# A change to a kernel

A Trainium2 kernel in raw Bass. Each change is traced through the code before it is run; then its result is given, and at the end why.

## The inputs

From the reference program:

~~~python
D_MODEL = 1024
BATCH = 1
SEQ = 512
DEPTH = 1
GRID_W = 64
CTX_LEN = 256
MIX_WIDTH = D_MODEL
HG_WIDTH = MIX_WIDTH // 2
HG_HEADS = 4
HG_KDIM = 128
HG_KEYS = HG_HEADS * HG_KDIM
HG_VDIM = HG_WIDTH // HG_HEADS
SC_WIDTH = MIX_WIDTH - HG_WIDTH
CONV_W = 3
CHUNK = 32
N_EXPERTS = 16
EC_CAPACITY = 2
EXPERT_DFF = 2 * D_MODEL
N_MOD = 6
EPS = 1e-6
IN_COLS = 3 * HG_KEYS + 2 * HG_WIDTH + 3 * SC_WIDTH
D_MIX = D_MODEL
HEAD_DIM = 64
RWKV_HEADS = 6
D_RWKV = RWKV_HEADS * HEAD_DIM
DECAY_LORA = 64
AAA_LORA = 64
GATE_LORA = 128
RWKV_LNX_EPS = 64e-5
MOBA_HEADS = 6
D_MOBA = MOBA_HEADS * HEAD_DIM
MOBA_BLOCK = 256
MOBA_TOPK = 3
MOBA_QCHUNK = 32
GMLP_GROUPS = 4
D_GMLP = GMLP_GROUPS * HEAD_DIM
GMLP_CHUNK = 128
D_FF = ((8 * D_MODEL // 3 + 255) // 256) * 256
NORM_EPS = 1e-6
A_COLS = 3 * D_RWKV + DECAY_LORA + AAA_LORA + GATE_LORA
B_COLS = 3 * D_MOBA
C_COLS = 2 * D_GMLP
D_IN = A_COLS + B_COLS + C_COLS
_first_inputs = second_inputs
_narrow_inputs = second_inputs
def setup_inputs(seed=0):
    out = dict(first_inputs(seed))
    for name, value in second_inputs(seed + 1).items():
        if name != "x":
            out[name + "_2"] = value
    for name, value in third_inputs(seed + 2).items():
        if name != "x":
            out[name + "_3"] = value
    return out
def setup_inputs(seed=0):
    import zlib
    import numpy as np
    out = dict(_drawn_inputs(seed))
    spreads = {}
    factors = {}
    for name, (base, spread) in spreads.items():
        noise = np.random.default_rng([zlib.crc32(name.encode()), seed]).standard_normal(out[name].shape)
        drawn = base * np.exp(spread * noise) if base else spread * noise
        out[name] = jnp.asarray(drawn.astype(out[name].dtype))
    for name, factor in factors.items():
        out[name] = (out[name] * factor).astype(out[name].dtype)
    return out
~~~

## The kernel

This version passes the check below. Parts that the changes do not touch are left out, as marked.

~~~python
from contextlib import ExitStack
import numpy as np
import concourse.bass as bass
from concourse import mybir
F32 = mybir.dt.float32
U32 = mybir.dt.uint32
I32 = mybir.dt.int32
ALU = mybir.AluOpType
ACT = mybir.ActivationFunctionType
AX = mybir.AxisListType
P = 128
D = 1024
T = 512
TC = 256
KD = D // P
TT = T // P
# ... lines 17 to 20 left out
EXPERTS = 16
CAP = 2 * T // EXPERTS
# ... lines 23 to 31 left out
WT = 32
RING = 3
EXP_CHUNKS = 3 * D * DFF1 // (P * P * WT)
# ... lines 35 to 63 left out
CHUNK0, BANK0 = {}, {}
_c = _b = 0
for _name, _f, _k, _banks in PRODUCTS:
    CHUNK0[_name], BANK0[_name] = _c, _b
    _c += -(-_f * _k // WT)
    _b += _banks
NCHUNKS = _c
EXP_START = CHUNK0["experts"]
EXP_END = EXP_START + EXPERTS * EXP_CHUNKS
EXP_RING = 6
LENT0 = CHUNK0["wout2"] - 1
LENT1 = CHUNK0["wout2"] + 1
def slot_use(g):
    held = lambda slot: EXP_START // RING + (slot < EXP_START % RING)
    if g < EXP_START:
# ... lines 79 to 91 stand in the diff
    places, chunk, at = {}, 0, 0
    for p in range(4):
        for b, (_, n) in enumerate(deep_blocks(k_tiles)):
            if at + 4 * n > WT:
                chunk, at = chunk + 1, 0
            places[p, b] = chunk, at
            at += 4 * n
# ... lines 99 to 108 left out
CONSTANTS = [
    ("ident", 128), ("ones", 128), ("ones64", 128), ("lt", 128), ("le", 128), ("future", 128),
    ("swap", 128), ("eps", 4), ("invf", 1), ("sgn", 1),
    ("blk_le", 128), ("blk_ge", 128), ("iota", 512), ("reset", 512), ("tok", 4), ("own16", 16),
# ... lines 113 to 115 left out
    at, out = 0, {}
# ... lines 117 to 136 left out
def three_blocks(nc, x_in, ctx_in, vec_in, const_in, levels_in, pos_in, w_in, out):
    with ExitStack() as stack:
        S = Semaphores(nc, stack)
        sb = lambda name, shape, dt=F32: stack.enter_context(nc.sbuf_tensor(name, shape, dt))
        ring = sb("ring", [P, RING, WT, P])
        X = sb("X", [P, KD, T])
        H = sb("H", [P, KD, T])
        A = sb("A", [P, ARENA, T])
# ... lines 145 to 147 left out
        PS = stack.enter_context(nc.psum_tensor("PS", [P, 8, T], F32))
        def vcol(name, j, n=1):
            return vec[:, VOFF[name][0] + j:VOFF[name][0] + j + n]
        def ccol(name, j=0, n=1):
            return con[:, COFF[name][0] + j:COFF[name][0] + j + n]
        ident, ones, ones64 = ccol("ident", 0, P), ccol("ones", 0, P), ccol("ones64", 0, P)
# ... lines 154 to 164 left out
        GATES = small[:, 256:332].rearrange("p (t e) -> p t e", t=TT)
        AFF = GATES[:, :, 1:1 + EXPERTS]
        TOPV = small[0:EXPERTS, 332:340]
        PLACE = small[:, 340:412].rearrange("p (t e) -> p t e", t=TT)
        RSTD1, ROUTE0 = small[:, 412:416], small[:, 416:432]
        PAIR = small[:, 432:434]
        SHIFT_D, SHIFT_C = small[0:EXPERTS, 434:450], small[0:EXPERTS, 450:451]
        def drained(eng, name, f):
            g = BANK0[name] + f
            eng.wait_ge(S[f"drained{g % 4}"], g // 4 + 1)
        def all_drained(eng, name, banks):
            for f in range(max(0, banks - 4), banks):
                drained(eng, name, f)
        def product_ready(eng, name, f):
            g = BANK0[name] + f
            eng.wait_ge(S["product"], g + 1)
            return PS[:, g % 4, :], S[f"drained{g % 4}"]
        def open_bank(name, f):
            g = BANK0[name] + f
            if g >= 4:
                nc.tensor.wait_ge(S[f"drained{g % 4}"], bank_uses(name, f))
            return PS[:, g % 4, :]
        def bank_uses(name, f):
            return (BANK0[name] + f) // 4
# ... lines 189 to 200 stand in the diff
                chunk_loaded(nc.tensor, g)
            v = slot_view(slot_use(g)[0])[:, n % WT:n % WT + wide, :]
            return v.rearrange("p a b -> p (a b)") if wide > 1 else v[:, 0, :]
        def products(name, fs, k_tiles, moving, out_width=T, tile0=0):
            begun = False
            for f in fs:
                bank = open_bank(name, f)
                for k in range(k_tiles):
# ... lines 209 to 212 left out
                    if begun and k < k_tiles - 1:
                        mm.then_inc(S["chunk_used"], 1)
                        begun = False
                mm.then_inc(S["product"], 1)
        def products_loop(name, moving, rounds, f0=0, k_tiles=8):
            per = WT // k_tiles
            assert (RING * per) % 4 == 0 and f0 % per == 0
            with nc.tensor.Fori(0, rounds) as i:
                for s in range(RING):
                    g = CHUNK0[name] + f0 // per + s
                    slot, uses = slot_use(g)
                    nc.tensor.wait_ge(S[f"loaded{slot}"], i * 16 + 16 * uses)
                    for j in range(per):
                        f = f0 + s * per + j
                        b = (BANK0[name] + f) % 4
                        nc.tensor.wait_ge(S[f"drained{b}"], i * (RING * per // 4) + bank_uses(name, f))
                        for k in range(k_tiles):
                            mm = nc.tensor.matmul(PS[:, b, :], ring[:, slot, j * k_tiles + k, :], moving(k),
                                                  start=k == 0, stop=k == k_tiles - 1)
                            if j == k == 0:
                                mm.then_inc(S["chunk_used"], 1)
                        mm.then_inc(S["product"], 1)
        def first_products(pe, name, raw, sums, norm_at=4):
            base = S.next("pe", "raw", 8) - 8
            banks = [open_bank(name, f) for f in range(4)]
            for k in range(8):
                pe.wait_ge(S["raw"], base + k + 1)
                for f in range(4):
                    mm = nc.tensor.matmul(banks[f], weight_tile(name, 8 * f + k), raw(k), start=k == 0, stop=k == 7)
                    if k == f == 0:
                        mm.then_inc(S["chunk_used"], 1)
                    if k == 7:
                        mm.then_inc(S["product"], 1)
# ... lines 246 to 249 left out
        def products_as_ready(pe, name, moving, signal):
            banks = [open_bank(name, f) for f in range(4)]
            for k in range(8):
                pe.wait_ge(S[signal], k + 1)
                for f in range(4):
                    mm = nc.tensor.matmul(banks[f], weight_tile(name, 8 * f + k), moving(k), start=k == 0, stop=k == 7)
                    if k == f == 0:
                        mm.then_inc(S["chunk_used"], 1)
                    if k == 7:
                        mm.then_inc(S["product"], 1)
# ... lines 260 to 267 left out
        def first_products_by_halves(pe, name, raw, mean1):
            base = S.next("pe", "raw", 16) - 16
            banks = [open_bank(name, f) for f in range(4)]
            for h in range(2):
                for k in range(8):
                    pe.wait_ge(S["raw"], base + 8 * h + k + 1)
                    for f in range(4):
                        mm = nc.tensor.matmul(banks[f][:, half_of(h)], weight_tile(name, 8 * f + k),
                                              raw(k)[:, half_of(h)], start=k == 0, stop=k == 7)
                        if h == k == f == 0:
                            mm.then_inc(S["chunk_used"], 1)
                        if h == 1 and k == 7:
                            mm.then_inc(S["product"], 1)
                    if h == 0 and k == 1:
                        mean1()
                    if h == 1 and k == 2:
                        pe.wait_ge(S["sumsq"], S.next("pe", "sumsq"))
                        nc.tensor.matmul(PS[:, 5, :], mean, H[:, 0, :], start=True, stop=True).then_inc(S["mean"], 1)
# ... lines 286 to 293 left out
        def products_by_halves(pe, name, k_tiles, moving, sq, f0=0):
            products(name, range(f0, 7), k_tiles, moving, tile0=f0 * k_tiles)
            for h in range(2):
                for k in range(k_tiles):
# ... lines 298 to 300 left out
                    if n % WT == 0 and h == (k > 0):
                        mm.then_inc(S["chunk_used"], 1)
                    if h and k == 3:
                        half_mean(pe, 0, sq)
                mm.then_inc(S["last"], 1)
        def other_products(name, moving, nf):
            rounds = (nf - 4) // (RING * WT // 8)
# ... lines 308 to 315 left out
        FAST, at = {}, 0
# ... lines 317 to 330 left out
        def fast_products(pe, name, between=None):
            u0, pairs, (T1, T2, T3, T4), S_, _ = FAST[name]
            base_t, base_h = S.next("pe", "tsum", 4) - 4, S.next("pe", "h_ready", 8) - 8
            for p in range(pairs):
# ... lines 335 to 345 left out
                def product(n, w, x, more=False):
# ... lines 347 to 443 left out
        DEEP = {}
# ... lines 445 to 476 left out
        def deep_summed(name, p, what, b):
            nb = len(DEEP[name]["blocks"])
            before = sum(4 * 7 * len(d["blocks"]) + len(d["blocks"]) for d in DEEP.values() if d["n"] < DEEP[name]["n"])
# ... lines 480 to 483 left out
        def deep_weights(name, p, b):
            chunk, at = DEEP[name]["places"][p, b]
# ... lines 486 to 498 left out
        def deep_products(pe, name):
# ... lines 500 to 502 left out
            def product(p, prod, b, w, x):
# ... lines 504 to 555 left out
        def deep_mean(pe, name, h):
            d = DEEP[name]
            acc, _, last = d["sq"]
# ... lines 559 to 657 left out
        def deep_act(act, name):
# ... lines 659 to 673 left out
            nc.scalar.activation(d["sq"][1][:, 0:TC], H[:, 6, 0:TC], ACT.Square).then_inc(S["deep_sq"], 1)
# ... lines 675 to 680 left out
        def link(eng, engine, ins):
            ins.then_inc(S[f"{engine}_step"], 1)
            eng.wait_ge(S[f"{engine}_step"], S.next(engine, f"{engine}_step"))
        def norm_squares(act, src, sq, n):
            for k in range(n):
                nc.scalar.activation(sq(k), src(k), ACT.Square).then_inc(S["squared"], 1)
        def norm_sum(pe, sq, n, bank, stat=None):
# ... lines 688 to 691 left out
        def norm_power(act, bank, r, width, eps_col=None, scale=None):
# ... lines 693 to 699 left out
        HC = A[:, 38:42, :].rearrange("p a t -> p (a t)").rearrange("p (k t) -> p k t", t=TC)
        CX = A[:, 42:46, :].rearrange("p a t -> p (a t)").rearrange("p (k t) -> p k t", t=TC)
        MROW = lambda n: A[:, 49, n % 4 * P:(n % 4 + 1) * P]
        RX, RC = a(46), A[:, 47, 0:TC]
# ... lines 704 to 712 left out
        def first_sync(sp):
            def load(g, i=None, step=0):
                slot = slot_use(g)[0]
                src = w_in[g] if i is None else w_in[i * step + g]
                sp.dma_start(slot_view(slot), src.rearrange("p (a b) -> p a b", b=P)).then_inc(S[f"loaded{slot}"], 16)
            v1, c1 = VOFF["norm_ffn"][0], COFF["blk_le"][0]
            sp.dma_start(vec[:, 0:v1], vec_in[:, 0:v1]).then_inc(S["c2_in"], 16)
            load(0)
            sp.dma_start(con[:, 0:c1], const_in[:, 0:c1]).then_inc(S["con_in"], 16)
            sp.dma_start(X[:, :, :], x_in).then_inc(S["x_in"], 16)
            load(1)
            sp.dma_start(CX, ctx_in).then_inc(S["ctx_in"], 16)
            load(2)
            for g in range(RING, EXP_START):
                sp.wait_ge(S["chunk_used"], g - RING + 2)
                load(g)
# ... lines 729 to 743 stand in the diff
                    sp.wait_ge(S["att_heads"], HEADS2)
                else:
                    sp.wait_ge(S["chunk_used"], g - RING + 3)
                if g == CHUNK0["wout2"]:
                    sp.wait_ge(S["gmlp_dve"], 5)
                load(g)
            first = LENT1 + 2
            rounds = (NCHUNKS - first) // RING
            with sp.Fori(0, rounds) as i:
                for n in range(RING):
                    sp.wait_ge(S["chunk_used"], i * RING + (first + n - RING + 3))
                    load(first + n, i, RING)
            for g in range(first + rounds * RING, NCHUNKS):
                sp.wait_ge(S["chunk_used"], g - RING + 3)
                load(g)
        def first_tensor(pe):
            pe.wait_ge(S["act_once"], SILU_DONE)
            for n in range(8):
# ... lines 762 to 768 left out
                if n == 1:
                    norm_sum(pe, lambda k: H[:, k, :], 8, PS[:, 5, :])
# ... lines 771 to 775 left out
            for n, f in enumerate(ORDER1):
# ... lines 777 to 779 left out
                for k in range(8):
# ... lines 781 to 784 left out
                    if (n * 8 + k) % WT == 0:
                        mm.then_inc(S["chunk_used"], 1)
                    if k == 7:
                        mm.then_inc(S["product"], 1)
                    if both:
                        mc = nc.tensor.matmul(bank_c[:, 0:TC], w, HC[:, k, :], start=k == 0, stop=k == 7)
                if both:
                    mc.then_inc(S["product"], 1)
# ... lines 793 to 829 left out
                    nc.tensor.matmul(banks[f], weight_tile("wout1", 8 * f + k), A[:, k, :], start=k == 0, stop=False)
            pe.wait_ge(S["mixed1"], HEADS1)
            for f in range(3):
                for k in (3, 7):
                    mm = nc.tensor.matmul(banks[f], weight_tile("wout1", 8 * f + k), A[:, k, :], start=False, stop=k == 7)
                    if k == 7:
                        mm.then_inc(S["product"], 1)
                    elif f == 0:
                        mm.then_inc(S["chunk_used"], 1)
# ... lines 839 to 843 left out
            def tokens_first(k):
# ... lines 845 to 847 left out
                mm.then_inc(S["product"], 1)
            for f in range(3, 8):
                products("wout1", [f], 8, lambda k: A[:, k, :], tile0=8 * f)
# ... lines 851 to 870 left out
            for tt in range(TT):
                mm = nc.tensor.transpose(PS[:, 7, tt * EXPERTS:(tt + 1) * EXPERTS], LRAW[:, tt * P:(tt + 1) * P],
                                         ident[0:EXPERTS, 0:EXPERTS])
# ... lines 874 to 877 left out
            for tt in range(TT):
                mm = nc.tensor.transpose(PS[0:EXPERTS, 7, tt * P:(tt + 1) * P], AFF[:, tt, :], ident)
# ... lines 880 to 892 left out
            for tt in range(TT):
                mm = nc.tensor.transpose(PS[:, 7, tt * EXPERTS:(tt + 1) * EXPERTS], PLACED[:, tt * P:(tt + 1) * P],
                                         ident[0:EXPERTS, 0:EXPERTS])
            mm.then_inc(S["routed_pe"], 1)
            all_drained(pe, "tok1", 8)
            pe.wait_ge(S["pick"], 1)
            for k in range(8):
# ... lines 900 to 906 stand in the diff
        ST = (a(36), a(37), a(43), a(44))
        SC = lambda h, d: a(ZF + 4 * d + h)
        VT = lambda h: a(I1 + h)
        CTOK = (a(51), a(52))
        TOTAL = (small[:, 220:236], small[:, 236:252])
        OSUM, ORR = small[:, 192:196], small[:, 196:200]
        by_tile = lambda v: v.rearrange("p (a b) -> p a b", b=P)
        late_dest = lambda i: a(dest1(LATE1[i // 2][i % 2]))
        late_index = lambda f: next(2 * c + pair.index(f) for c, pair in enumerate(LATE1) if f in pair)
# ... lines 916 to 922 left out
        def ada_unit(pe, n, bank, name, tile0):
            for k in range(8):
                for half in range(2):
                    mm = nc.tensor.matmul(PS[64 * half:64 * half + 2, bank, 0:P], SILU_C[:, k, :],
                                          weight_tile(name, tile0 + 2 * k + half), start=k == 0, stop=k == 7)
                    if (tile0 + 2 * k + half) % WT == 0:
                        mm.then_inc(S["chunk_used"], 1)
            mm.then_inc(S["ada"], 1)
        def ada_turn(pe, n, bank, col=P):
# ... lines 932 to 945 left out
        def ada_mod_dve(dve, n0, units, bank, col=P):
# ... lines 947 to 954 left out
        def late_product(pe, c, j, ks):
            for k in ks:
# ... lines 957 to 965 left out
                if j == k == 0:
                    mm.then_inc(S["chunk_used"], 1)
# ... lines 968 to 977 left out
        def linear_attention_tensor(pe):
# ... lines 979 to 1034 left out
            for u in range(8):
                h, d = u // 2, u % 2
                last = u == 7
# ... lines 1038 to 1129 left out
        def running_sums_dve(dve, u):
# ... lines 1131 to 1142 left out
            dve.sem_inc(S["cum"], 1)
# ... lines 1144 to 1152 left out
        def linear_attention_dve(dve):
# ... lines 1154 to 1160 left out
            def states(u, g):
# ... lines 1162 to 1167 left out
                for m in range(4 * g, 4 * g + 4):
# ... lines 1169 to 1175 left out
                    if m % 4 == 2:
                        v.then_inc(S["sgroup"], 1)
                        dve.wait_ge(S["sgroup"], 4 * u + g + 1)
                        if g == 3:
                            dve.sem_inc(S["kv_used"], 1)
# ... lines 1181 to 1195 left out
            turn = 1
            for u in range(8):
                h, d = u // 2, u % 2
                last = u == 7
# ... lines 1200 to 1221 left out
                if last:
# ... lines 1223 to 1225 left out
                if d == 0 and h:
                    turn += 1
                    output_done(h - 1, turn)
                if d == 1 and h + 1 < HEADS1:
                    turn += 1
                    values_dve(dve, h + 1, turn)
                if not last:
# ... lines 1233 to 1239 left out
            output_done(HEADS1 - 1, 8)
            dve.wait_ge(S["mod"], mods(19))
            link(dve, "dve", nc.vector.scalar_tensor_tensor(GF, MOD[:, 32:40, 0], 1.0, vcol("norm_ffn", 0, 8),
                                                            ALU.add, ALU.mult))
        HTOK = A[:, 0:8, :].rearrange("p (a b) t -> p a (b t)", a=TT)
        SQ1, SQ_SUM = (A[:, 8, :], A[:, 9, :], A[:, 16, :]), A[:, 10, :]
        PICK = A[:, 11, :].rearrange("p (a s) -> p a s", a=TT)
# ... lines 1247 to 1261 stand in the diff
                if first and tt == 0:
# ... lines 1263 to 1348 stand in the diff
            with act.Fori(0, EXPERTS // 2) as i:
                for b in range(2):
                    at = lambda per, n: i * (2 * per) + (b * per + n)
                    def turned(c):
                        act.wait_ge(S["hid_turned"], at(4, c + 5))
                        if c == 0:
                            act.wait_ge(S["chunk_used"], expert_chunks(i, EXP_CHUNKS * b))
                        nc.scalar.activation(HT[:, 4 * c:4 * c + 4, :].rearrange("p a b -> p (a b)"),
                                             PS[:, 4 + c % 2, 0:4 * CAP], ACT.Copy).then_inc(S["turned_out"], 1)
                    for c in range(4):
                        act.wait_ge(S["chunk_used"], expert_chunks(i, EXP_CHUNKS * b + 2 * c + 2))
                        act.wait_ge(S["hid"], at(4, c + 1))
                        nc.scalar.activation(SG[c % 2], PS[0:CAP, c % 2, :], ACT.Silu).then_inc(S["silu"], 1)
                        if c:
                            turned(c - 1)
                    turned(3)
                act.wait_ge(S["gath"], i * 2 + 4)
                gathered_act(act)
        def gathered_act(act):
            for k in range(8):
                v = nc.scalar.activation(XS[:, k, :], PS[:, 2 + k // 4, k % 4 * P:(k % 4 + 1) * P], ACT.Identity,
# ... lines 1370 to 1377 stand in the diff
            slots = ccol("iota", 1, CAP)
            nc.vector.tensor_tensor(PICK.rearrange("p a (e s) -> p a e s", e=2), at.unsqueeze(3).to_broadcast([P, TT, 2, CAP]),
                                    slots.unsqueeze(1).unsqueeze(1).to_broadcast([P, TT, 2, CAP]), ALU.is_equal
# ... lines 1381 to 1414 stand in the diff
            act.wait_ge(S["x_in"], 16)
            norm_squares(act, lambda k: X[:, k, :], lambda k: H[:, k, :], 8)
            act.wait_ge(S["con_in"], 16)
            norm_power(act, PS[:, 5, :], RX, D)
            act.wait_ge(S["ctx_in"], 16)
            norm_squares(act, lambda k: CX[:, k, :], lambda k: HC[:, k, :], 8)
# ... lines 1421 to 1423 left out
            nc.scalar.activation(OMLB, LB, ACT.Identity, scale=-1.0, bias=ccol("ones", 0)).then_inc(S["c_act"], 1)
# ... lines 1425 to 1445 left out
            for k in range(8):
                drained(act, "wout1", k)
# ... lines 1448 to 1477 left out
            act.wait_ge(S["gath"], 2)
# ... lines 1479 to 1491 left out
        def first_dve(dve):
            for n in range(6):
                ada_rows_dve(dve, n, n % 2)
                if n in (3, 5):
                    dst, src, r = (H, X, RX) if n == 3 else (HC, CX, RC)
# ... lines 1497 to 1563 left out
            for k in range(8):
# ... lines 1565 to 1569 left out
                drained(dve, "wout1", k)
                nc.vector.tensor_scalar(H[:, k, :], X[:, k, :], GF[:, k:k + 1], None, ALU.mult).then_inc(S["gained"], 1)
# ... lines 1572 to 1596 left out
            link(dve, "dve", nc.vector.tensor_copy(AFT[0], PS[0:EXPERTS, 7, :]))
            for r in range(CAP // 8):
                link(dve, "dve", nc.vector.max(TOPV, AFT[r % 2]))
                link(dve, "dve", nc.vector.match_replace(AFT[1 - r % 2], TOPV, AFT[r % 2], -1.0))
            link(dve, "dve", nc.vector.tensor_scalar(TAKEN, AFT[0], 0.0, None, ALU.is_lt))
            link(dve, "dve", nc.vector.tensor_tensor_scan(PLACED, ccol("onerow", 0, T)[0:EXPERTS, :], TAKEN, 0.0,
                                                          ALU.mult, ALU.add))
            nc.vector.tensor_tensor(PLACED, PLACED, TAKEN, ALU.mult).then_inc(S["routed_dve"], 1)
            dve.wait_ge(S["routed_pe"], 5)
# ... lines 1606 to 1618 stand in the diff
        LEVELS = con[:, COFF["blk_le"][0]:COFF["blk_le"][0] + 2 * INV_LEVELS * P]
        level = lambda n, turned: LEVELS[:, (turned * INV_LEVELS + n) * P:(turned * INV_LEVELS + n + 1) * P]
        as_tiles = lambda v: v.rearrange("p (a b) -> p a b", b=P)
        def pre_norm_half(act, h, ks, gain, raw):
            for k in ks:
                act.wait_ge(S["x_new"], S.next("act", "x_new"))
                nc.scalar.activation(raw(k)[:, half_of(h)], X[:, k, half_of(h)], ACT.Identity, scale=vcol(gain, k)
                                     ).then_inc(S["raw"], 1)
                nc.scalar.activation(H[:, k, half_of(h)], X[:, k, half_of(h)], ACT.Square).then_inc(S["xsq"], 1)
        def normed_input(pe):
            base, waited = S.next("pe", "h_ready", 8) - 8, set()
            def tile(k):
# ... lines 1631 to 1633 left out
                return H[:, k, :]
# ... lines 1635 to 1650 left out
        def pre_norm_dve(dve, raw, fast=None):
# ... lines 1652 to 1656 left out
            for k in range(8):
                nc.vector.tensor_tensor(H[:, k, :], raw(k), R2, ALU.mult).then_inc(S["h_ready"], 1)
# ... lines 1659 to 1662 left out
        def post_norm_dve(dve, name, gain, sq):
            for k in range(7):
                bank, done = product_ready(dve, name, k)
                dve.wait_ge(S["msq"], S.next("dve", "msq"))
                nc.vector.tensor_copy(H[:, k, :], bank).then_inc(done, 1)
# ... lines 1668 to 1675 left out
        def scaled_added_dve(dve, h, gain):
            dve.wait_ge(S["rstd"], S.next("dve", "rstd"))
            for k in range(9):
# ... lines 1679 to 1682 left out
                if k:
                    x = X[:, k - 1, half_of(h)]
                    dve.wait_ge(S["scaled"], S.next("dve", "scaled"))
                    nc.vector.tensor_tensor(x, x, H[:, k - 1, half_of(h)], ALU.add).then_inc(S["x_new"], 1)
        def last_half_act(act, h, sq):
            act.wait_ge(S["last"], S.next("act", "last"))
# ... lines 1689 to 1732 left out
        def block1_norms_act(act):
            act.wait_ge(S["c_dve"], 4)
            for k in range(8):
                act.wait_ge(S["comb_out"], 4 * EXPERTS + k + 1)
                nc.scalar.activation(RAW(k), X[:, k, :], ACT.Identity, scale=GAIN12[:, k:k + 1]).then_inc(S["raw"], 1)
                nc.scalar.activation(H[:, k, :], X[:, k, :], ACT.Square).then_inc(S["xsq"], 1)
# ... lines 1739 to 2429 left out
        CQ, CKV, KROPE, GLU_A, GLU_B = 0, 3, 5, 6, 14
        QN, QR, COS, SIN, ANG, NUM = 8, 16, 20, 21, 22, 23
# ... lines 2432 to 2439 left out
        def third_tensor(pe):
# ... lines 2441 to 2446 left out
            def swapped(j):
                src = KROPE if j == 0 else QR + j - 1
# ... lines 2449 to 2460 left out
            for f in range(20, 28):
                half, tt = (f - 20) // TT, (f - 20) % TT
# ... lines 2463 to 2540 left out
        def third_uqkv(f):
            if f < 20:
                return a(QN + f if f < 8 else QR + f - 8 if f < 12 else KN + f - 12)
            half, tt = (f - 20) // TT, (f - 20) % TT
# ... lines 2545 to 2677 left out
def deep_weights_laid(w):
    k, f = w.shape
    tiles = w.reshape(k // P, P, f // P, P).transpose(1, 2, 0, 3)
    places = deep_places(k // P)
    out = np.zeros((max(c for c, _ in places.values()) + 1, P, WT, P), w.dtype)
    for (p, b), (chunk, at) in places.items():
# ... lines 2684 to 2692 left out
def weight_stream(i):
    w_in = i["w_in"][0].reshape(D, -1, P)
# ... lines 2695 to 2700 left out
    for e in range(EXPERTS):
        wide = lambda w: w.reshape(2, 4, P, DFF1 // T, T).transpose(3, 0, 2, 1, 4)
        gate_up = np.stack([wide(i["w_gate"][0, e]), wide(i["w_up"][0, e])], axis=4)
        down = i["w_down"][0, e].reshape(4, 4, P, D).transpose(0, 2, 1, 3).reshape(4, P, WT * P)
        out += [gate_up.reshape(8, P, WT * P), down]
    f = i["w_ffn_in_2"][0]
    half = f.shape[1] // 2
# ... lines 2708 to 2796 left out
~~~

## The check

Each version is built for the chip and then run in the instruction-level simulator with its race detector on. The run must end, and the outputs must be finite and agree with the reference within bounds. A version can fail by a data race, a semaphore race, a deadlock, NaN or inf, wrong values, a read of memory that it has not written, or a refusal by the build. The simulator fills memory that was never written with NaN and refuses most reads of bytes that still belong to an earlier tile.

## Change 1, to the kernel above

~~~diff
--- before.py
+++ after.py
@@ -79,13 +79,19 @@
         return g % RING, g // RING + 1
     if g < EXP_END:
         n = g - EXP_START
-        if n % EXP_RING < RING:
-            return RING + n % EXP_RING, n // EXP_RING + 1
-        slot = (EXP_START + n % EXP_RING) % RING
-        return slot, held(slot) + n // EXP_RING + 1
+        if n in LENT_ONCE:
+            return LENT_ONCE[n], 1
+        m = {4: 3, 6: 4, 7: 5}.get(n, n if n < 3 else n - len(LENT_ONCE))
+        if m % EXP_RING < RING:
+            return RING + m % EXP_RING, m // EXP_RING + 1
+        slot = (EXP_START + m % EXP_RING) % RING
+        return slot, held(slot) + m // EXP_RING + 1
     m = g - EXP_END
-    slot = (EXP_START + m) % RING
-    return slot, held(slot) + EXPERTS * EXP_CHUNKS // EXP_RING + m // RING + 1
+    slot = (EXP_START + 1 + m) % RING
+    last = (EXPERTS * EXP_CHUNKS - len(LENT_ONCE)) // EXP_RING
+    return slot, held(slot) + last + (slot == EXP_START % RING) + m // RING + 1
+LENT_ONCE = {3: 6, 5: 7}
+SCATTERED = (41, 42, 43, 50, 51, 52, 14, 15)
 def deep_blocks(k_tiles):
     return [(k, min(4, (k_tiles - k) // 2)) for k in range(0, k_tiles, 8)]
 def deep_places(k_tiles):
@@ -189,12 +195,27 @@
         def slot_view(slot):
             if slot < RING:
                 return ring[:, slot, :, :]
+            if slot == 7:
+                return H[:, :, :].rearrange("p a t -> p (a t)").rearrange("p (a b) -> p a b", b=P)
             at = 17 + 8 * (slot - RING)
             return A[:, at:at + 8, :].rearrange("p a t -> p (a t)").rearrange("p (a b) -> p a b", b=P)
         def chunk_loaded(eng, g):
             slot, uses = slot_use(g)
             eng.wait_ge(S[f"loaded{slot}"], 16 * uses)
             return slot_view(slot)
+        def expert_tile(slot, n):
+            if slot == 6:
+                return A[:, SCATTERED[n // 4], :]
+            return slot_view(slot)[:, n:n + 4, :].rearrange("p a b -> p (a b)")
+        def expert_chunk_loaded(eng, i, g):
+            slot, uses = slot_use(g)
+            if slot == 6:
+                eng.wait_ge(S["x_in"], 16 + 3 * 16)
+            elif slot == 7:
+                eng.wait_ge(S["ctx_in"], 16 + 16)
+            else:
+                eng.wait_ge(S[f"loaded{slot}"], i * (2 * EXP_CHUNKS // EXP_RING * 16) + 16 * uses)
+            return slot
         def weight_tile(name, n, wide=1):
             g = CHUNK0[name] + n // WT
             if n % WT == 0:
@@ -729,15 +750,36 @@
                 if g == CHUNK0["win1"]:
                     sp.dma_start(vec[:, v1:], vec_in[:, v1:]).then_inc(S["inputs"], 16)
                     sp.dma_start(con[:, c1:], const_in[:, c1:]).then_inc(S["inputs"], 16)
-            for n in range(EXP_RING):
-                sp.wait_ge(S["chunk_used"], CHUNK0["wout1"] + 1 if n < RING else EXP_START - EXP_RING + n + 2)
+            def load_scattered(n):
+                src = w_in[EXP_START + n].rearrange("p (a t) -> p a t", t=T)
+                for at, tile, tiles in ((0, 41, 3), (3, 50, 3), (6, 14, 2)):
+                    sp.dma_start(A[:, tile:tile + tiles, :], src[:, at:at + tiles, :]).then_inc(S["x_in"], 16)
+            def used(n):
+                return EXP_START + n + 2
+            sp.wait_ge(S["chunk_used"], CHUNK0["wout1"] + 1)
+            for n in range(3):
                 load(EXP_START + n)
-            with sp.Fori(0, EXPERTS * EXP_CHUNKS // EXP_RING - 1) as i:
-                for n in range(EXP_RING):
-                    sp.wait_ge(S["chunk_used"], i * EXP_RING + (EXP_START + n + 2))
-                    load(EXP_START + EXP_RING + n, i, EXP_RING)
-            for g in range(EXP_END, EXP_END + RING):
-                sp.wait_ge(S["chunk_used"], g - RING + 2)
+            load_scattered(3)
+            sp.wait_ge(S["chunk_used"], EXP_START - 1)
+            load(EXP_START + 4)
+            sp.wait_ge(S["product"], BANK0["tok1"] + 8)
+            sp.dma_start(slot_view(7), w_in[EXP_START + 5].rearrange("p (a b) -> p a b", b=P)).then_inc(S["ctx_in"], 16)
+            for n in (6, 7):
+                sp.wait_ge(S["chunk_used"], EXP_START + n - 6)
+                load(EXP_START + n)
+            for n, before in zip(range(8, 14), (0, 1, 2, 4, 6, 7)):
+                sp.wait_ge(S["chunk_used"], used(before))
+                load(EXP_START + n)
+            rounds = (EXPERTS * EXP_CHUNKS - 14) // EXP_RING
+            with sp.Fori(0, rounds) as i:
+                for n in range(14, 14 + EXP_RING):
+                    sp.wait_ge(S["chunk_used"], i * EXP_RING + used(n - EXP_RING))
+                    load(EXP_START + n, i, EXP_RING)
+            for n in range(14 + rounds * EXP_RING, EXPERTS * EXP_CHUNKS):
+                sp.wait_ge(S["chunk_used"], used(n - EXP_RING))
+                load(EXP_START + n)
+            for g, before in zip(range(EXP_END, EXP_END + RING), (138, 139, 143)):
+                sp.wait_ge(S["chunk_used"], used(before))
                 load(g)
             for g in range(EXP_END + RING, LENT1 + 2):
                 if g == LENT1:
@@ -900,7 +942,7 @@
                 gather_tile(pe, k, first=k == 0)
             experts_tensor(pe)
             for k in range(8):
-                combine_tile(pe, k, EXPERTS // 2, 6)
+                combine_tile(pe, k, EXPERTS // 2, bank=6)
         TF, LF, PR, CU, RE = a(32), a(33), a(34), a(35), a(46)
         TK, KI, KE, OT, KET, OSQ = a(38), a(45), a(47), a(48), a(50), a(51)
         QD = (a(41), a(42))
@@ -1247,15 +1289,15 @@
         XS = A[:, 12:14, :].rearrange("p a t -> p (a t)").rearrange("p (k s) -> p k s", s=2 * CAP)
         YS = A[:, 14:16, :].rearrange("p a t -> p (a t)")
         PUT = A[:, 16, :]
-        SG = [A[CAP:P, 42 + b, :] for b in range(2)]
+        SG = [A[CAP:P, 44 + b, :] for b in range(2)]
         HID = A[0:CAP, 44:48, :]
         HT = A[:, 48:50, :].rearrange("p a t -> p (a t)").rearrange("p (k s) -> p k s", s=CAP)
-        AFT = (A[0:EXPERTS, 50, :], A[0:EXPERTS, 51, :])
+        AFT = (A[0:EXPERTS, 47, :], A[0:EXPERTS, 48, :])
         LRAW, TAKEN, PLACED = A[0:EXPERTS, 44, :], A[0:EXPERTS, 45, :], A[0:EXPERTS, 46, :]
-        def gather_tile(pe, k, i=None, first=False):
+        def gather_tile(pe, k, i=None, i0=0, first=False):
             half = k // 4
             if k % 4 == 0 and i is not None:
-                pe.wait_ge(S["comb_out"], i * 8 + (7 + half))
+                pe.wait_ge(S["comb_out"], i * 8 + (8 * i0 + 7 + half))
             for tt in range(TT):
                 mm = nc.tensor.matmul(PS[:, 2 + half, k % 4 * P:(k % 4 + 1) * P], HTOK[:, tt, k * P:(k + 1) * P],
                                       PICK[:, tt, :], start=tt == 0, stop=tt == TT - 1)
@@ -1263,86 +1305,86 @@
                     mm.then_inc(S["chunk_used"], 1)
             if k % 4 == 3:
                 mm.then_inc(S["gath"], 1)
-        def combine_tile(pe, k, i, bank=2):
+        def combine_tile(pe, k, i, i0=0, bank=2):
             if k == 0:
-                pe.wait_ge(S["y_out"], i * 2 + 1)
-                pe.wait_ge(S["put"], i + 1)
+                pe.wait_ge(S["y_out"], i * 2 + (2 * i0 + 1))
+                pe.wait_ge(S["put"], i + (i0 + 1))
             if k < 2:
-                pe.wait_ge(S["gath_out"], i * 2 + (k + 1))
+                pe.wait_ge(S["gath_out"], i * 2 + (2 * i0 + k + 1))
                 if k and bank == 2:
-                    pe.wait_ge(S["pair"], i + 1)
+                    pe.wait_ge(S["pair"], i + (i0 + 1))
             else:
-                pe.wait_ge(S["comb_out"], i * 8 + (k - 1))
+                pe.wait_ge(S["comb_out"], i * 8 + (8 * i0 + k - 1))
             nc.tensor.matmul(PS[:, bank + k % 2, :], YS[:, k * P:(k + 1) * P], PUT, start=True, stop=True
                              ).then_inc(S["comb"], 1)
         def expert_chunks(i, n):
             return i * (2 * EXP_CHUNKS) + (CHUNK0["experts"] + 1 + n)
         def experts_tensor(pe):
             pe.sem_inc(S["hid_turned"], 4)
-            g0 = CHUNK0["experts"]
-            with pe.Fori(0, EXPERTS // 2) as i:
-                for b in range(2):
-                    at = lambda per, n: i * (2 * per) + (b * per + n)
-                    chunk = [12 * b]
-                    def arrive():
-                        n = chunk[0]
-                        g = g0 + n
-                        if n < 8:
-                            combine_tile(pe, n, i)
-                        elif 12 <= n < 20:
-                            if n == 12:
-                                pe.wait_ge(S["pick"], i + 2)
-                            gather_tile(pe, n - 12, i)
-                        slot, uses = slot_use(g)
-                        pe.wait_ge(S[f"loaded{slot}"], i * (2 * EXP_CHUNKS // EXP_RING * 16) + 16 * uses)
-                        chunk[0] += 1
-                        return slot_view(slot)
-                    def turn(c):
-                        pe.wait_ge(S["hid"], at(4, c + 3))
-                        pe.wait_ge(S["turned_out"], at(4, c + 1))
-                        for j in range(4):
-                            mm = nc.tensor.matmul(PS[:, 4 + c % 2, j * CAP:(j + 1) * CAP],
-                                                  HID[:, c, j * P:(j + 1) * P], ident[0:CAP, 0:CAP],
-                                                  start=True, stop=True)
-                        mm.then_inc(S["hid_turned"], 1)
-                    def down(c):
-                        w = arrive()
-                        pe.wait_ge(S["turned_out"], at(4, c + 3))
-                        if c == 0:
-                            pe.wait_ge(S["y_out"], at(1, 1))
-                        for j in range(4):
-                            for half in range(2):
-                                n = 8 * j + 4 * half
-                                mm = nc.tensor.matmul(PS[CAP * half:CAP * (half + 1), 6 + half, :], HT[:, 4 * c + j, :],
-                                                      w[:, n:n + 4, :].rearrange("p a b -> p (a b)"),
-                                                      start=c == j == 0, stop=c == j == 3)
-                        mm.then_inc(S["chunk_used"], 1)
-                    pe.wait_ge(S["gath_out"], i * 2 + 2)
-                    if b == 0:
-                        for tt in range(TT):
-                            mm = nc.tensor.matmul(PS[:, 3, 0:EXPERTS + 3], PICK[:, tt, :], GATES[:, tt, :],
-                                                  start=tt == 0, stop=tt == TT - 1)
-                        mm.then_inc(S["slots"], 1)
-                    for c in range(4):
-                        for k in range(8):
-                            if k % 4 == 0:
-                                w = arrive()
-                            if k == 0:
-                                pe.wait_ge(S["silu"], at(4, c + 1))
-                                pe.wait_ge(S["hid"], at(4, c + 1))
-                            for up in range(2):
-                                n = 8 * (k % 4) + 4 * up
-                                mm = nc.tensor.matmul(PS[CAP * up:CAP * (up + 1), c % 2, :], XS[:, k, CAP * b:CAP * (b + 1)],
-                                                      w[:, n:n + 4, :].rearrange("p a b -> p (a b)"), start=k == 0, stop=k == 7)
-                            if k % 4 == 3:
-                                mm.then_inc(S["chunk_used"], 1)
-                        if c:
-                            turn(c - 1)
-                    down(0)
-                    turn(3)
-                    down(1)
-                    down(2)
-                    down(3)
+            pe.sem_inc(S["comb"], 8)
+            expert_pair_tensor(pe, 0, 0)
+            with pe.Fori(0, EXPERTS // 2 - 1) as i:
+                expert_pair_tensor(pe, i, 1)
+        def expert_pair_tensor(pe, i, i0):
+            g0 = CHUNK0["experts"] + 2 * EXP_CHUNKS * i0
+            for b in range(2):
+                at = lambda per, n: i * (2 * per) + (2 * per * i0 + b * per + n)
+                chunk = [12 * b]
+                def arrive():
+                    n = chunk[0]
+                    if n < 8:
+                        if i0:
+                            combine_tile(pe, n, i, i0)
+                    elif 12 <= n < 20:
+                        if n == 12:
+                            pe.wait_ge(S["pick"], i + (i0 + 2))
+                        gather_tile(pe, n - 12, i, i0)
+                    chunk[0] += 1
+                    return expert_chunk_loaded(pe, i, g0 + n)
+                def turn(c):
+                    pe.wait_ge(S["hid"], at(4, c + 3))
+                    pe.wait_ge(S["turned_out"], at(4, c + 1))
+                    for j in range(4):
+                        mm = nc.tensor.matmul(PS[:, 4 + c % 2, j * CAP:(j + 1) * CAP],
+                                              HID[:, c, j * P:(j + 1) * P], ident[0:CAP, 0:CAP],
+                                              start=True, stop=True)
+                    mm.then_inc(S["hid_turned"], 1)
+                def down(c):
+                    slot = arrive()
+                    pe.wait_ge(S["turned_out"], at(4, c + 3))
+                    if c == 0:
+                        pe.wait_ge(S["y_out"], at(1, 1))
+                    for j in range(4):
+                        for half in range(2):
+                            mm = nc.tensor.matmul(PS[CAP * half:CAP * (half + 1), 6 + half, :], HT[:, 4 * c + j, :],
+                                                  expert_tile(slot, 8 * j + 4 * half),
+                                                  start=c == j == 0, stop=c == j == 3)
+                    mm.then_inc(S["chunk_used"], 1)
+                pe.wait_ge(S["gath_out"], i * 2 + (2 * i0 + 2))
+                if b == 0:
+                    for tt in range(TT):
+                        mm = nc.tensor.matmul(PS[:, 3, 0:EXPERTS + 3], PICK[:, tt, :], GATES[:, tt, :],
+                                              start=tt == 0, stop=tt == TT - 1)
+                    mm.then_inc(S["slots"], 1)
+                for c in range(4):
+                    for k in range(8):
+                        if k % 4 == 0:
+                            slot = arrive()
+                        if k == 0:
+                            pe.wait_ge(S["silu"], at(4, c + 1))
+                            pe.wait_ge(S["hid"], at(4, c + 1))
+                        for up in range(2):
+                            mm = nc.tensor.matmul(PS[CAP * up:CAP * (up + 1), c % 2, :], XS[:, k, CAP * b:CAP * (b + 1)],
+                                                  expert_tile(slot, 8 * (k % 4) + 4 * up), start=k == 0, stop=k == 7)
+                        if k % 4 == 3:
+                            mm.then_inc(S["chunk_used"], 1)
+                    if c:
+                        turn(c - 1)
+                down(0)
+                turn(3)
+                down(1)
+                down(2)
+                down(3)
         def experts_act(act):
             act.sem_inc(S["silu"], 2)
             act.sem_inc(S["turned_out"], 2)
@@ -1370,8 +1412,8 @@
                                          bias=MOD[:, 24 + k, 0:1])
                 if k % 4 == 3:
                     v.then_inc(S["gath_out"], 1)
-        def combined_dve(dve, k, i, bank=2):
-            dve.wait_ge(S["comb"], i * 8 + (k + 1))
+        def combined_dve(dve, k, i, i0=0, bank=2):
+            dve.wait_ge(S["comb"], i * 8 + (8 * i0 + k + 1))
             nc.vector.scalar_tensor_tensor(X[:, k, :], PS[:, bank + k % 2, :], MOD[:, 40 + k, 0:1], X[:, k, :], ALU.mult, ALU.add
                                            ).then_inc(S["comb_out"], 1)
         def pick_dve(at):
@@ -1381,34 +1423,41 @@
                                     ).then_inc(S["pick"], 1)
         def experts_dve(dve):
             dve.sem_inc(S["hid"], 2)
-            with dve.Fori(0, EXPERTS // 2) as i:
-                dve.wait_ge(S["slots"], i + 1)
-                dve.wait_ge(S["put"], i + 1)
-                nc.vector.tensor_copy(PAIR[:, 0:1], PS[:, 3, 0:1])
-                nc.vector.tensor_copy(PAIR[0:CAP, 1:2], PS[0:CAP, 3, bass.ds(i * 2 + 1, 1)])
-                nc.vector.tensor_copy(PAIR[CAP:P, 1:2], PS[CAP:P, 3, bass.ds(i * 2 + 2, 1)]).then_inc(S["pair"], 1)
-                for b in range(2):
-                    at = lambda per, n: i * (2 * per) + (b * per + n)
-                    for c in range(4):
-                        if b == 0:
-                            combined_dve(dve, 2 * c, i)
-                            combined_dve(dve, 2 * c + 1, i)
-                        dve.wait_ge(S["silu"], at(4, c + 3))
-                        dve.wait_ge(S["hid_turned"], at(4, c + 1))
-                        nc.vector.tensor_tensor(HID[:, c, :], SG[c % 2], PS[CAP:P, c % 2, :],
-                                                ALU.mult).then_inc(S["hid"], 1)
-                    if b == 0:
-                        dve.wait_ge(S["gath"], i * 2 + 2)
-                        pick_dve(PLACE[:, :, bass.ds(i * 2 + 2, 2)])
-                    else:
-                        dve.wait_ge(S["pair"], i + 1)
-                        nc.vector.tensor_scalar(PUT, ccol("iota", 0, T), PAIR[:, 0:1], PAIR[:, 1:2], ALU.is_equal, ALU.mult
-                                                ).then_inc(S["put"], 1)
-                    dve.wait_ge(S["chunk_used"], expert_chunks(i, EXP_CHUNKS * (b + 1)))
-                    for half in range(2):
-                        v = nc.vector.tensor_copy(YS[CAP * b:CAP * (b + 1), half * T:(half + 1) * T],
-                                                  PS[CAP * half:CAP * (half + 1), 6 + half, :])
-                    v.then_inc(S["y_out"], 1)
+            dve.sem_inc(S["put"], 1)
+            dve.sem_inc(S["y_out"], 1)
+            dve.sem_inc(S["comb_out"], 8)
+            expert_pair_dve(dve, 0, 0)
+            with dve.Fori(0, EXPERTS // 2 - 1) as i:
+                expert_pair_dve(dve, i, 1)
+        def expert_pair_dve(dve, i, i0):
+            column = lambda n, w: bass.ds(i * 2 + (2 * i0 + n), w) if i0 else slice(n, n + w)
+            dve.wait_ge(S["slots"], i + (i0 + 1))
+            dve.wait_ge(S["put"], i + (i0 + 1))
+            nc.vector.tensor_copy(PAIR[:, 0:1], PS[:, 3, 0:1])
+            nc.vector.tensor_copy(PAIR[0:CAP, 1:2], PS[0:CAP, 3, column(1, 1)])
+            nc.vector.tensor_copy(PAIR[CAP:P, 1:2], PS[CAP:P, 3, column(2, 1)]).then_inc(S["pair"], 1)
+            for b in range(2):
+                at = lambda per, n: i * (2 * per) + (2 * per * i0 + b * per + n)
+                for c in range(4):
+                    if b == 0 and i0:
+                        combined_dve(dve, 2 * c, i, i0)
+                        combined_dve(dve, 2 * c + 1, i, i0)
+                    dve.wait_ge(S["silu"], at(4, c + 3))
+                    dve.wait_ge(S["hid_turned"], at(4, c + 1))
+                    nc.vector.tensor_tensor(HID[:, c, :], SG[c % 2], PS[CAP:P, c % 2, :],
+                                            ALU.mult).then_inc(S["hid"], 1)
+                if b == 0:
+                    dve.wait_ge(S["gath"], i * 2 + (2 * i0 + 2))
+                    pick_dve(PLACE[:, :, column(2, 2)])
+                else:
+                    dve.wait_ge(S["pair"], i + (i0 + 1))
+                    nc.vector.tensor_scalar(PUT, ccol("iota", 0, T), PAIR[:, 0:1], PAIR[:, 1:2], ALU.is_equal, ALU.mult
+                                            ).then_inc(S["put"], 1)
+                dve.wait_ge(S["chunk_used"], expert_chunks(i, 2 * EXP_CHUNKS * i0 + EXP_CHUNKS * (b + 1)))
+                for half in range(2):
+                    v = nc.vector.tensor_copy(YS[CAP * b:CAP * (b + 1), half * T:(half + 1) * T],
+                                              PS[CAP * half:CAP * (half + 1), 6 + half, :])
+                v.then_inc(S["y_out"], 1)
         def first_act(act):
             act.wait_ge(S["c2_in"], 16)
             nc.scalar.activation(SILU_C.rearrange("p a b -> p (a b)"), vcol("c2", 0, 16), ACT.Silu).then_inc(S["act_once"], 1)
@@ -1606,13 +1655,11 @@
             link(dve, "dve", nc.vector.tensor_copy(PLACE[:, :, 0:EXPERTS],
                                                    PS[:, 7, 0:TT * EXPERTS].rearrange("p (t e) -> p t e", e=EXPERTS)))
             pick_dve(PLACE[:, :, 0:2])
-            nc.vector.memset(PUT, 0.0).then_inc(S["put"], 1)
-            nc.vector.memset(YS, 0.0).then_inc(S["y_out"], 1)
             experts_dve(dve)
             nc.vector.tensor_tensor(GAIN12, vcol("norm_final", 0, 8), vcol("pre_mix", 0, 8), ALU.mult
                                     ).then_inc(S["c_dve"], 1)
             for k in range(8):
-                combined_dve(dve, k, EXPERTS // 2, 6)
+                combined_dve(dve, k, EXPERTS // 2, bank=6)
             dve.wait_ge(S["comb_out"], 4 * EXPERTS + 8)
         DUMMYC = small[:, 252:253]
         R2 = a(52)
~~~

### Trace

1. Hunks in order.
   - `slot_use`: expert chunks 3 and 5 go to slots 6 and 7. The rest are renumbered by `m`, and the slots after `EXP_END` rotate by one.
   - `slot_view`, `expert_tile`, `expert_chunk_loaded`: slot 7 is `H`. Slot 6 is eight scattered tiles of `A`. `x_in` and `ctx_in` are reused.
   - `first_sync`: new load order, new `chunk_used` waits, and constants `(138, 139, 143)`.
   - Combine calls take `bank=6` by keyword.
   - `SG` moves to tiles 44 and 45, `AFT` to tiles 47 and 48.
   - `gather_tile`, `combine_tile` and `combined_dve` gain `i0`.
   - `experts_tensor` and `experts_dve`: pair 0 is peeled without combining, and `sem_inc` pre-credits `comb`, `put`, `y_out`, `comb_out`.
   - The memsets of `PUT` and `YS` go.

2. Sizes. `weight_stream` reshapes the gate and up weights to `(8, P, WT * P)` = 8·128·4096 elements = 2·1024·2048, so `DFF1` is 2048. `EXP_CHUNKS` = 3·1024·2048/(128·128·32) = 12, matching `chunk = [12 * b]`. `EXPERTS` is 16, so there are 192 expert chunks, numbered 0 to 191.

3. Slot map, first trips. n = 0, 1, 2 give slots 3, 4, 5. n = 4, 6, 7 give m = 3, 4, 5, hence ring slots s, s+1, s+2 mod 3, with s = `EXP_START % RING`. n = 8 gives m = 6: slot 3, use 2. n = 9, 10 follow in slots 4, 5. n = 11, 12, 13 (m = 9, 10, 11) take s, s+1, s+2. Predecessors are 0, 1, 2, 4, 6, 7, the tuple in the zip exactly.

4. Convention of `chunk_used`. The first gather adds one extra count and each expert chunk counts on its last matmul, as `expert_chunks` has it (`CHUNK0["experts"] + 1 + n` for n finished). `used(n)` = `EXP_START + n + 2` therefore means chunk n is finished. Before the experts, chunk 4 replaces `EXP_START - 3` and waits `EXP_START - 1`; chunks 6 and 7 wait `EXP_START` and `EXP_START + 1`. These agree with the older formula g − RING + 2.

5. Middle trips. `rounds` = (192 − 14)//6 = 29, covering n = 14 to 187, each waiting for n − 6. For n = 14, m = 12 and slot 3, whose predecessor is n = 8: correct. On the PE side, a pair advances 24 chunks, four uses of each of six slots, and `2 * EXP_CHUNKS // EXP_RING * 16` = 64 matches. The tail n = 188 to 191 waits for 182 to 185.

6. Do the counts after the experts agree? There are 190 values of m; 190//6 = 31 with 4 left, so slot s has 32 uses and s+1, s+2 have 31. The code adds `(slot == EXP_START % RING)`, which matches. The slots for `EXP_END + 0, 1, 2` are s+1, s+2, s.

7. Who last held those slots? m%6 = 4 last at m = 184, n = 186; m = 185 is n = 187; m = 189 is n = 191. The loads wait `zip(range(EXP_END, EXP_END + RING), (138, 139, 143))`. Each number is 48 too small: they would fit 144 chunks, not 192.

8. Does an earlier wait on the queue cover this? The wait just before is `used(185)`, for load 191. `used(138)`, `used(139)` and `used(143)` are already met, so sync issues loads `EXP_END`, `EXP_END + 1`, `EXP_END + 2` at once after 191. Chunk 186 is the seventh of the last expert (c = 3, first half); its matmuls read slot s+1 only after chunk 185. Nothing holds the DMA into slot s+1 behind them, and the same goes for chunk 187 in s+2.

9. Slot s is worse. Load 191 and load `EXP_END + 2` both write it, issued three DMAs apart with no wait between that needs the first to land. The Trainium skill's DMA page says two DMAs through the same engine or queue are not ordered in their writes; only a full completion wait orders them. So two DMA writes overlap, and chunk 191's matmuls also meet the later write. Both loads add 16 to one `loaded` semaphore, so PE's wait for 191 can also be met by mixed increments.

10. Could an earlier place fail first? Scattered load 3 waits `CHUNK0["wout1"] + 1`. That increment sits on the k = 3, f = 0 matmul after `pe.wait_ge(S["mixed1"], HEADS1)`, so the heads are done. Other users of 14, 15, 50 to 52 are partly in lines left out; no printed line conflicts. `x_in` reaches 64 through three DMAs, and the wait asks `16 + 3 * 16`.

11. Slot 7 over `H`: `sp.wait_ge(S["product"], BANK0["tok1"] + 8)` follows the token products that read `H`. The next printed writer is `block1_norms_act`, after all the combining.

12. Are removed memsets missed? `YS` partitions 0–63 and 64–127 are written by b = 0 and b = 1 of pair 0 before any combine; `PUT` is written in b = 1 before its `put` increment. Tiles 14 and 15 hold chunk 3, while the first `YS` write waits for 12 finished chunks.

13. Pair 0 drops the `pair` wait that sat in `combine_tile`. Can gather overwrite bank 3 under the `PAIR` copies? PE reaches n = 16 after `turn` waits on `hid`, incremented by VectorE multiplies that stand behind those copies in its strict FIFO queue. That protects the reads. `comb` starts at 8 and `comb_out` at 8; seven looped pairs bring `comb_out` to 64 and the final eight to 72, as `4 * EXPERTS + 8` asks.

14. `SG` uses partitions 64–127 of tiles 44 and 45, `HID` 0–63: disjoint. `AFT` in 47 and 48 ends before `HID` and `HT` are written.

15. Weighing. The fault is the three stale constants at the end of the expert loads. Unordered accesses to ring slots exist on every schedule: writes of loads 191 and `EXP_END + 2`, and writes under the reads of 186, 187 and 191. The shared semaphore and wrong values are secondary symptoms. The forecast is a data race, met when the last expert's chunks are being consumed.

Verdict before the run: it fails with a data race (chance of passing: 4 in 100).

### Result

The version failed with a data race.

~~~text
RaceCondition: Single-core race (core 0)
WRITE(ring) without proper synchronization with prior op WRITE(ring) that updates loaded2 to 608, but this WRITE only waited on loaded2 >= 592. Both are SDMA packets (numbered per (queue, engine) ring, over the whole run, in the order their producers registered them): prior is packets on HWDGE queue of SP (qSPDynamicHW) engines 0,1,2,3,4,5,6,7,8,9,10,11,12,13,14,15 (#216 on engine 0); current is packets on HWDGE queue of SP (qSPDynamicHW) engines 0,1,2,3,4,5,6,7,8,9,10,11,12,13,14,15 (#222 on engine 0): same ring (engine 0), but no packet from #216 up to (not including) #222 carries DMB or WB, [cut]
Prior Instruction I-180 :  SP DMACopy out=[dt.float32@ring_set+8192:[[12288, 128], [1, 4096]], R64[SP_bcreg0_lo:SP_bcreg0_hi]] in=[dt.float32@in_weights_set:R[SP_tmp_178][[4096, 128], [1, 4096]], R64[SP_bcreg0_lo:SP_bcreg0_hi]] queue=qSPDynamicHW mode=Copy oob_is_err=True cce_op=AluOpType.bypass single_packet=False ant_dge_precooked=True  update:S[loaded2]+=16
Current Instruction I-200 :  SP DMACopy wait:S[chunk_used]>=162 out=[dt.float32@ring_set+8192:[[12288, 128], [1, 4096]]] in=[dt.float32@in_weights_set+112197632:[[4096, 128], [1, 4096]]] queue=qSPDynamicHW mode=Copy oob_is_err=True cce_op=AluOpType.bypass single_packet=False ant_dge_precooked=True  update:S[loaded2]+=16
~~~

## Trying a fix

Steps 7 and 8 found it. `chunk_used>=162` is `used(138)` with `EXP_START` 22; the input offset is chunk 214, `EXP_END`, in slot 2. The prior load is chunk 186, whose arrival makes `loaded2` 608. The loads need 186, 187 and 191. The message is cut.

~~~diff
--- before.py
+++ after.py
@@ -779,5 +779,5 @@
                 sp.wait_ge(S["chunk_used"], used(n - EXP_RING))
                 load(EXP_START + n)
-            for g, before in zip(range(EXP_END, EXP_END + RING), (138, 139, 143)):
+            for g, before in zip(range(EXP_END, EXP_END + RING), (186, 187, 191)):
                 sp.wait_ge(S["chunk_used"], used(before))
                 load(g)
~~~

Each load now waits for the last matmul of its slot's previous chunk, which itself waited for that chunk's arrival, so earlier writes and reads are both ordered. The waits become 210, 211 and 215; all expert loads are issued before them, so no cycle arises. Use counts after the rotation agree. The remaining risk is a hidden fault in later blocks: rotated slots, or `x_in` and `ctx_in` in unprinted lines. Chance of passing: 88 in 100.

The patched version passed the check.

The run confirms that waiting for chunks 186, 187 and 191 removes the race; the patched version was not run on a chip. The patch cures the fault and keeps every other part of the change. It gives up only the early issue of the three loads after the experts. The race had stopped the failing run, so the later code shows its result only in the patched run, which found nothing hidden. No other printed wait needs the same mend.

## Why change 1 failed

The deciding rule is the Trainium skill's DMA page: one queue does not order two DMAs' writes; only the full completion count does. In this kernel a reload must therefore stand behind a wait that follows that count for its slot's last load, and TensorE's matmuls give it.

Before the change, `sp.wait_ge(S["chunk_used"], g - RING + 2)` supplied this: it asked for chunks 189, 190 and 191, the last in their slots under the old map. A chip could be harmed too: by that page the writes are unordered, and nothing holds load 214 off before chunk 186 is read (not run).

The trace in hindsight. The forecast was right. Steps 7 and 8 decided it. One detail outside the fault is false: step 11 puts `block1_norms_act` after all the combining, but it writes `H[:, k, :]` once `comb_out` reaches `4 * EXPERTS + k + 1`, when later tiles may still wait for their final combine. Chunk 5 is finished by then, so the conclusion stands.

The reported pair is in slot s+1, write against write. Step 8 named that slot only as a write under reads, and step 9 gave the write pair for slot s, which comes later on the queue. Slots s+1 and s+2 have the same kind of write pair, since no wait before their reloads needs loads 186 and 187 to land, so "Slot s is worse" in step 9 does not hold in kind. The cause is the same.

The shared-semaphore fault of step 9 is absent from the patched version, where `used(191)` holds back the second load. The patched version keeps the `H` load, the scattered tiles and the removal of the memsets, which settles the doubts of steps 10 to 14 in the simulator; steps 10 and 11 rested partly on left-out lines.

To carry over. When a change renumbers ring slots, recompute for each hard-coded reload wait the last chunk that filled the slot, from the full chunk count. A DMA queue does not keep a reload behind an earlier load of the same slot.
